# A change to a kernel

A Trainium2 kernel in Tile. Each change is traced through the code before it is run; then its result is given, and at the end why.

## The inputs

From the reference program:

~~~python
D_MODEL = 2048
BATCH = 1
SEQ = 256
DEPTH = 2
D_MIX = D_MODEL
HEAD_DIM = 128
D_ATTN = D_MIX // 2
D_GMLP = D_MIX - D_ATTN
N_HEADS = D_ATTN // HEAD_DIM
GMLP_GROUP = 128
N_GMLP_GROUPS = D_GMLP // GMLP_GROUP
CHUNK = 128
DILATED_PATTERNS = ((128, 1), (512, 4), (2048, 16))
BLK = 64
ROPE_THETA = 10000.0
D_FF = -(-(8 * D_MODEL) // (3 * 256)) * 256
D_IN = 3 * D_ATTN + 2 * D_GMLP
EPS = 1e-6
NEG = -1e30
kernel_name = "hybrid_dilated_attn_gmlp_encoder"
_drawn_inputs = setup_inputs
def setup_inputs(seed: int = 0) -> dict:
    key = jax.random.key(seed)
    ks = jax.random.split(key, 14)
    f32 = jnp.float32
    nrm = lambda k, shape, scale: jax.random.normal(k, shape, f32) * scale
    gain = lambda k, shape: 1.0 + 0.02 * jax.random.normal(k, shape, f32)
    return {
        "x": jax.random.normal(ks[0], (BATCH, SEQ, D_MODEL), f32),
        "norm1_g": gain(ks[1], (DEPTH, D_MODEL)),
        "w_in": nrm(ks[2], (DEPTH, D_MODEL, D_IN), D_MODEL ** -0.5),
        "gmlp_ln_g": gain(ks[3], (DEPTH, D_GMLP)),
        "w_spatial": nrm(ks[4], (DEPTH, N_GMLP_GROUPS, CHUNK, CHUNK), CHUNK ** -0.5),
        "b_spatial": gain(ks[5], (DEPTH, N_GMLP_GROUPS, CHUNK)),
        "mix_norm_attn_g": gain(ks[6], (DEPTH, D_ATTN)),
        "mix_norm_gmlp_g": gain(ks[7], (DEPTH, D_GMLP)),
        "w_out": nrm(ks[8], (DEPTH, D_MIX, D_MODEL), D_MIX ** -0.5),
        "norm2_g": gain(ks[9], (DEPTH, D_MODEL)),
        "w_gate": nrm(ks[10], (DEPTH, D_MODEL, D_FF), D_MODEL ** -0.5),
        "w_up": nrm(ks[11], (DEPTH, D_MODEL, D_FF), D_MODEL ** -0.5),
        "w_down": nrm(ks[12], (DEPTH, D_FF, D_MODEL), D_FF ** -0.5),
        "final_g": gain(ks[13], (D_MODEL,)),
    }
def setup_inputs(seed=0):
    import zlib
    import numpy as np
    out = dict(_drawn_inputs(seed))
    spreads = {}
    factors = {'gmlp_ln_g': 5.87,
     'b_spatial': 5.575,
     'mix_norm_attn_g': 3.695,
     'mix_norm_gmlp_g': 3.834,
     'norm2_g': 3.74,
     'final_g': 2.786}
    for name, (base, spread) in spreads.items():
        noise = np.random.default_rng([zlib.crc32(name.encode()), seed]).standard_normal(out[name].shape)
        drawn = base * np.exp(spread * noise) if base else spread * noise
        out[name] = __import__('jax').numpy.asarray(drawn.astype(out[name].dtype))
    for name, factor in factors.items():
        out[name] = (out[name] * factor).astype(out[name].dtype)
    return out
~~~

## The kernel

This version passes the check below.

~~~python
from contextlib import ExitStack
import concourse.bass as bass
import concourse.tile as tile
from concourse import mybir
from concourse._compat import with_exitstack
from concourse.masks import make_identity
F32 = mybir.dt.float32
F32R = mybir.dt.float32r
AF = mybir.ActivationFunctionType
ALU = mybir.AluOpType
AX = mybir.AxisListType
P = 128
D = 2048
SEQ = 256
DEPTH = 2
NT = SEQ // P
HD = 128
NH = 8
DA = NH * HD
DG = D - DA
NG = DG // P
DFF = 5632
DIN = 3 * DA + 2 * DG
NB = 512
KD = D // P
EPS = 1e-6
NEG = -1e30
SCALE = HD ** -0.5
KR = 4
GC = 2 * KD + 2 * 8
FF_PARTS = (4, 4, 3)
CH = 1024
KCH = {"tok": 2, "feat": 4}
LA_DMA = 3
LA_SPLIT = 3
START = 2
WARM = 4
PACE = 2
PACED = ("q", "k")
TAIL = 3
TERMS = ((0, 0), (0, 1), (1, 0))
W_IN = tuple(
    [("v", "tok", 2 * DA + i * NB, i) for i in range(2)]
    + [(what, "feat", c + m * 2 * P, m) for m in range(NH // 2) for what, c in (("q", 0), ("k", DA))]
    + [("gv", "tok", 3 * DA + DG + i * NB, i) for i in range(2)]
    + [("u", "tok", 3 * DA + i * NB, i) for i in range(2)]
)
def _units():
    for l in range(DEPTH):
        for what, form, col, idx in W_IN:
            yield l, "w_in", form, 0, KD, col, what, idx
        for what, row, kt in (("oa", 0, NH), ("og", DA, NG)):
            for m in range(KD // 2):
                yield l, "w_out", "feat", row, kt, m * 2 * P, what, m
        j0 = 0
        for i, nj in enumerate(FF_PARTS):
            for m in range(2 * j0, 2 * (j0 + nj)):
                yield l, "w_gate", "feat", 0, KD, m * 2 * P, "gate", m
                yield l, "w_up", "feat", 0, KD, m * 2 * P, "up", m
            form, width = ("feat", 2 * P) if l + 1 < DEPTH else ("tok", NB)
            for m in range(D // width):
                yield l, "w_down", form, j0 * NB, nj * KR, m * width, f"down{i}", m
            j0 += nj
@with_exitstack
def encoder_kernel(ctx: ExitStack, tc: tile.TileContext, x, w, ws, lng, cols, fg, cs, msk, out):
    nc = tc.nc
    PSUM = bass.MemoryType.PSUM
    cpool = ctx.enter_context(tc.tile_pool(name="const", bufs=1))
    xpool = ctx.enter_context(tc.tile_pool(name="x", bufs=5))
    hpool = ctx.enter_context(tc.tile_pool(name="h", bufs=4))
    mpool = ctx.enter_context(tc.tile_pool(name="mf", bufs=5))
    rawp = ctx.enter_context(tc.tile_pool(name="raw", bufs=4))
    hip = ctx.enter_context(tc.tile_pool(name="hi", bufs=4))
    lop = ctx.enter_context(tc.tile_pool(name="lo", bufs=4))
    s4p = ctx.enter_context(tc.tile_pool(name="s4", bufs=4))
    s2p = ctx.enter_context(tc.tile_pool(name="s2", bufs=2))
    smp = ctx.enter_context(tc.tile_pool(name="small", bufs=4))
    mmp = ctx.enter_context(tc.tile_pool(name="mm", bufs=2, space=PSUM))
    sdp = ctx.enter_context(tc.tile_pool(name="sd", bufs=4, space=PSUM))
    ctx.enter_context(tc.manual_schedule())
    ident = cpool.tile([P, P], F32, name="ident")
    make_identity(nc, ident)
    ones = cpool.tile([P, P], F32, name="ones")
    nc.vector.memset(ones, 1.0)
    mhalf = cpool.tile([P, 1], F32, name="mhalf")
    nc.vector.memset(mhalf, -0.5)
    early = cpool.tile([P, 1], F32, name="early")
    nc.scalar.activation(out=early, in_=ones[:, :1], func=AF.Copy)
    warm = sdp.tile([P, P], F32, tag="sd", name="warm")
    for _ in range(WARM):
        nc.tensor.matmul(warm, lhsT=ident, rhs=ident, start=True, stop=True)
    xt = [xpool.tile([P, KR, SEQ], F32, tag="x", name=f"xt_{b}") for b in range(KD // KR)]
    colt = cpool.tile([P, DEPTH * (GC + NG)], F32, name="colt")
    cst = cpool.tile([P, 2, SEQ], F32, name="cst")
    mskt = cpool.tile([P, NT, SEQ], F32, name="mskt")
    csr = cpool.tile([P, 2, SEQ], F32, name="csr")
    def load_x(k0, k1):
        b = k0 // KR
        nc.sync.dma_start(out=xt[b][:, k0 - b * KR:k1 - b * KR, :], in_=x[:, k0:k1, :])
    def xpair(m):
        return xt[m // 2][:, 2 * (m % 2):2 * (m % 2) + 2, :]
    def gcol(l, which, k):
        return colt[:, l * GC + {"n1": 0, "a": KD, "g": KD + 8, "n2": KD + 16}[which] + k:][:, 0:1]
    def bcol(l, g):
        c = DEPTH * GC + l * NG + g
        return colt[:, c:c + 1]
    tasks = []
    state = {"slot": 0, "seq": 0, "pace": 0}
    def spawn(gen, delay=0, cost=1, rank=1):
        state["seq"] += 1
        tasks.append([state["slot"] + delay, (rank, state["seq"]), gen, cost])
    def step(task):
        try:
            n = next(task[2])
            task[0] = state["slot"] + (n or 0)
        except StopIteration:
            tasks.remove(task)
    busy = lambda: units[chunks[state["slot"]][0]][6] in PACED
    def run_side(limit=2):
        done = 0
        for task in sorted(tasks, key=lambda z: z[1]):
            if done >= limit:
                break
            if task[0] <= state["slot"]:
                if task[3] > 1:
                    if state["slot"] < state["pace"]:
                        continue
                    state["pace"] = state["slot"] + (PACE if busy() else 1)
                step(task)
                done += task[3]
    def force(cond):
        while not cond():
            assert tasks, "nothing left to run"
            step(min(tasks, key=lambda z: (z[0], z[1])))
    class KTiles:
        def __init__(self, pool, tag, name):
            self.t = pool.tile([P, KR, 2, SEQ], F32R, tag=tag, name=name)
            self.ready = [False] * KR
        def part(self, hl, k, t):
            return self.t[:, k, hl, t * P:(t + 1) * P]
    def put_split(kt, k, src, g):
        hi = kt.t[:, k, 0, :]
        nc.scalar.activation(out=hi, in_=src, func=AF.Copy, scale=g)
        nc.vector.scalar_tensor_tensor(
            out=kt.t[:, k, 1, :], in0=src, scalar=g, in1=hi.bitcast(F32), op0=ALU.mult, op1=ALU.subtract
        )
        kt.ready[k] = True
    def put_split2(kt, k, src):
        hi = kt.t[:, k:k + 2, 0, :]
        nc.scalar.activation(out=hi, in_=src, func=AF.Copy)
        nc.vector.tensor_tensor(out=kt.t[:, k:k + 2, 1, :], in0=src, in1=hi.bitcast(F32), op=ALU.subtract)
        kt.ready[k] = kt.ready[k + 1] = True
    def split_evac(dst, src):
        hi, lo = (dst[:, i].rearrange("p a b -> p (a b)") for i in range(2))
        nc.scalar.activation(out=hi, in_=src, func=AF.Copy)
        nc.vector.tensor_tensor(out=lo, in0=src, in1=hi.bitcast(F32), op=ALU.subtract)
    def transposes(src, k, name):
        ps = sdp.tile([P, 2, NT, P], F32, tag="sd", name=name)
        for j in range(2):
            for t in range(NT):
                nc.tensor.transpose(ps[:, j, t, :], src[:, t, (k + j) * P:(k + j + 1) * P], ident)
        return ps
    def rstd_of(ss, n, name):
        r = smp.tile([P, NT], F32, tag="rstd", name=f"rstd_{name}", bufs=4)
        nc.vector.tensor_scalar(out=r, in0=ss, scalar1=1.0 / n, scalar2=EPS, op0=ALU.mult, op1=ALU.add)
        nc.gpsimd.tensor_tensor(out=r, in0=r, in1=mhalf.to_broadcast([P, NT]), op=ALU.pow)
        return r
    def rstd_over_features(sq, n, name):
        ps = sdp.tile([P, NT], F32, tag="sd", name=f"ss_{name}")
        for t in range(NT):
            nc.tensor.matmul(
                ps[:, t:t + 1], lhsT=sq[:, t * P:(t + 1) * P], rhs=ones[:, :1], start=True, stop=True
            )
        return rstd_of(ps, n, name)
    def to_row(r, name):
        diag = s2p.tile([P, NT, P], F32, tag="sm", name=f"diag_{name}")
        for t in range(NT):
            nc.vector.tensor_scalar(out=diag[:, t, :], in0=ident, scalar1=r[:, t:t + 1], scalar2=None, op0=ALU.mult)
        yield 1
        ps = sdp.tile([P, SEQ], F32, tag="sd", name=f"row_{name}")
        nc.tensor.matmul(ps, lhsT=ones, rhs=diag.rearrange("p t q -> p (t q)"), start=True, stop=True)
        row = smp.tile([P, SEQ], F32, tag="rb", name=f"rb_{name}", bufs=1)
        nc.scalar.activation(out=row, in_=ps, func=AF.Copy)
        return row
    class Norm:
        def __init__(self, l, which):
            self.l, self.which = l, which
            self.acc = s2p.tile([P, 2, SEQ], F32, tag="acc", name=f"acc_{which}_{l}", bufs=1)
            self.blocks = [None] * (KD // KR)
            self.n = 0
            self.rstd = self.rb = None
        def put(self, m):
            l, w = self.l, self.which
            b, k = divmod(2 * m, KR)
            if self.blocks[b] is None:
                self.blocks[b] = KTiles(hpool, "h", f"h_{w}_{l}_{b}")
            for j in range(2):
                put_split(self.blocks[b], k + j, xt[b][:, k + j, :], gcol(l, w, 2 * m + j))
        def square(self, m):
            assert m == self.n
            if m == 0:
                nc.scalar.activation(out=self.acc, in_=xpair(m), func=AF.Square)
            else:
                sq = s2p.tile([P, 2, SEQ], F32, tag="junk", name=f"sq_{self.which}_{self.l}_{m}", bufs=1)
                nc.scalar.activation(out=sq, in_=xpair(m), func=AF.Square)
                nc.gpsimd.tensor_tensor(out=self.acc, in0=self.acc, in1=sq, op=ALU.add)
            self.n += 1
        def finish(self):
            name = f"{self.which}_{self.l}"
            a0 = self.acc[:, 0, :]
            nc.vector.tensor_tensor(out=a0, in0=a0, in1=self.acc[:, 1, :], op=ALU.add)
            yield 1
            self.rstd = rstd_over_features(a0, D, name)
            yield 1
            self.rb = yield from to_row(self.rstd, name)
        def pair(self, m):
            self.square(m)
            yield 1
            self.put(m)
            if self.n == KD // 2:
                yield from self.finish()
        def early(self, m, wait):
            self.put(m)
            yield wait
            self.square(m)
            if self.n == KD // 2:
                yield 1
                yield from self.finish()
        def scale(self, t):
            force(lambda: self.rstd is not None)
            return self.rstd[:, t:t + 1]
        def row(self):
            force(lambda: self.rb is not None)
            return self.rb
        def lhs(self, k):
            force(lambda: self.blocks[k // KR] is not None and self.blocks[k // KR].ready[k % KR])
            return self.blocks[k // KR], k % KR
    class Mixer:
        def __init__(self, l, norm):
            self.l, self.norm = l, norm
            self.qk = {}
            self.done_heads = 0
            self.a = [None, None]
            self.g = [None, None]
            self.s2 = s2p.tile([P, SEQ], F32, tag="s2a", name=f"s2a_{l}", bufs=1)
            self.o = None
            self.ssg = smp.tile([P, NT, 2], F32, tag="ssg", name=f"ssg_{l}")
            self.v = [None, None]
            self.u = [None, None]
            self.gv = None
            self.csr = False
            self.gv_ready = False
        def load(self):
            l = self.l
            self.lng = s4p.tile([P, DG], F32, tag="s4", name=f"lng_{l}")
            self.ws = s4p.tile([P, NG, P], F32, tag="s4", name=f"ws_{l}")
            nc.sync.dma_start(out=self.ws, in_=ws[l])
            nc.sync.dma_start(out=self.lng, in_=lng[l:l + 1, :].to_broadcast([P, DG]))
            yield 0
        def rope(self, name, m, ps):
            s = s2p.tile([P, 2, SEQ], F32, tag="rp", name=f"s_{name}_{self.l}_{m}", bufs=3)
            nc.scalar.activation(out=s, in_=ps[:, :, SEQ:], func=AF.Copy)
            nc.vector.tensor_tensor(out=s, in0=ps[:, :, :SEQ], in1=s, op=ALU.add)
            spawn(self.turn(name, m, s), rank=0)
        def turn(self, name, m, s):
            while self.norm.rb is None:
                yield 1
            if not self.csr:
                nc.vector.tensor_tensor(
                    out=csr, in0=cst, in1=self.norm.rb.rearrange("p (a t) -> p a t", a=1).to_broadcast([P, 2, SEQ]), op=ALU.mult
                )
                self.csr = True
            a = s2p.tile([P, 2, SEQ], F32, tag="rp", name=f"ra_{name}_{self.l}_{m}", bufs=3)
            b = s2p.tile([P, 2, SEQ], F32, tag="rp", name=f"rb_{name}_{self.l}_{m}", bufs=3)
            cos, sin = csr[:, 0:1, :], csr[:, 1:2, :]
            nc.gpsimd.tensor_tensor(out=a, in0=s, in1=cos.to_broadcast([P, 2, SEQ]), op=ALU.mult)
            h = HD // 2
            for to, of in ((slice(0, h), slice(h, HD)), (slice(h, HD), slice(0, h))):
                nc.vector.tensor_tensor(out=b[to], in0=s[of], in1=sin[of].to_broadcast([h, 2, SEQ]), op=ALU.mult)
            yield 1
            nc.gpsimd.tensor_tensor(out=a, in0=a, in1=b, op=ALU.add)
            yield 1
            dst = s4p.tile([P, 2, 2, SEQ], F32R, tag="s4", name=f"{name}T_{self.l}_{m}")
            split_evac(dst, a.rearrange("p f t -> p (f t)"))
            self.qk[name, m] = dst
            if name == "k":
                for f in range(2):
                    spawn(self.head(2 * m + f), delay=2, cost=2)
        def value(self, half, ps):
            while self.norm.rstd is None:
                yield 1
            v = mpool.tile([P, 2, NT, NB], F32R, tag="mf", name=f"v_{self.l}_{half}")
            if half == 0:
                self.o = mpool.tile([P, NH, SEQ], F32, tag="mf", name=f"o_{self.l}")
            for t in range(NT):
                nc.scalar.activation(out=v[:, 0, t, :], in_=ps[:, t], func=AF.Copy, scale=self.norm.scale(t))
                nc.vector.scalar_tensor_tensor(
                    out=v[:, 1, t, :], in0=ps[:, t], scalar=self.norm.scale(t), in1=v[:, 0, t, :].bitcast(F32),
                    op0=ALU.mult, op1=ALU.subtract,
                )
                yield 1
            self.v[half] = v
        def head(self, h):
            l = self.l
            m, f = divmod(h, 2)
            half, hh = divmod(h, 4)
            q, k = self.qk["q", m], self.qk["k", m]
            sp = sdp.tile([P, NT, SEQ], F32, tag="sd", name=f"sp_{l}_{h}")
            for t in range(NT):
                for n, (a, b) in enumerate(TERMS):
                    nc.tensor.matmul(
                        sp[:, t, :], lhsT=q[:, a, f, t * P:(t + 1) * P], rhs=k[:, b, f, :],
                        start=(n == 0), stop=(n == len(TERMS) - 1),
                    )
            sm = s2p.tile([P, NT, SEQ], F32, tag="sm", name=f"sm_{l}_{h}")
            nc.vector.scalar_tensor_tensor(
                out=sm.rearrange("p t k -> p (t k)"), in0=sp.rearrange("p t k -> p (t k)"), scalar=SCALE,
                in1=mskt.rearrange("p t k -> p (t k)"), op0=ALU.mult, op1=ALU.add,
            )
            mx = smp.tile([P, NT], F32, tag="mx", name=f"mx_{l}_{h}")
            nc.vector.tensor_reduce(out=mx, in_=sm, axis=AX.X, op=ALU.max, negate=True)
            den = smp.tile([P, NT], F32, tag="den", name=f"den_{l}_{h}")
            for t in range(NT):
                nc.scalar.activation(
                    out=sm[:, t, :], in_=sm[:, t, :], func=AF.Exp, bias=mx[:, t:t + 1], accum_out=den[:, t:t + 1]
                )
            rden = smp.tile([P, NT], F32, tag="rden", name=f"rden_{l}_{h}")
            nc.vector.reciprocal(out=rden, in_=den)
            for t in range(NT):
                nc.vector.tensor_scalar(
                    out=sm[:, t, :], in0=sm[:, t, :], scalar1=rden[:, t:t + 1], scalar2=None, op0=ALU.mult
                )
            yield 3
            pt = sdp.tile([P, NT, NT, P], F32, tag="sd", name=f"ptp_{l}_{h}")
            for c in range(NT):
                for t in range(NT):
                    nc.tensor.transpose(pt[:, c, t, :], sm[:, t, c * P:(c + 1) * P], ident)
            pT = s2p.tile([P, 2, NT, SEQ], F32R, tag="pT", name=f"pT_{l}_{h}")
            split_evac(pT, pt.rearrange("p c t q -> p (c t q)"))
            yield 2
            while self.v[half] is None:
                yield 1
            v = self.v[half]
            op = sdp.tile([P, SEQ], F32, tag="sd", name=f"op_{l}_{h}")
            for c in range(NT):
                for n, (a, b) in enumerate(TERMS):
                    nc.tensor.matmul(
                        op, lhsT=v[:, a, c, hh * HD:(hh + 1) * HD], rhs=pT[:, b, c, :],
                        start=(c == 0 and n == 0), stop=(c == NT - 1 and n == len(TERMS) - 1),
                    )
            nc.scalar.activation(out=self.o[:, h, :], in_=op, func=AF.Copy, scale=gcol(l, "a", h))
            if self.done_heads == 0:
                nc.scalar.activation(out=self.s2, in_=op, func=AF.Square)
            else:
                sq = s2p.tile([P, SEQ], F32, tag="junk", name=f"sqa_{l}_{h}", bufs=1)
                nc.scalar.activation(out=sq, in_=op, func=AF.Square)
                nc.vector.tensor_tensor(out=self.s2, in0=self.s2, in1=sq, op=ALU.add)
            self.done_heads += 1
            if self.done_heads == NH:
                yield 2
                r = rstd_over_features(self.s2, DA, f"a_{l}")
                yield 1
                r = yield from to_row(r, f"a_{l}")
                for b in range(2):
                    self.a[b] = KTiles(mpool, "mf", f"a_{l}_{b}")
                    for k in range(0, KR, 2):
                        yield 1
                        src = self.o[:, b * KR + k:b * KR + k + 2, :]
                        nc.vector.tensor_tensor(
                            out=src, in0=src, in1=r.rearrange("p (a t) -> p a t", a=1).to_broadcast([P, 2, SEQ]), op=ALU.mult
                        )
                        put_split2(self.a[b], k, src)
        def gate_v(self, half, ps):
            if self.gv is None:
                self.gv = mpool.tile([P, NT, DG], F32, tag="mf", name=f"gv_{self.l}")
                self.bn = smp.tile([P, NT, 2, 6], F32, tag="bn", name=f"bn_{self.l}", bufs=1)
            for t in range(NT):
                dst = self.gv[:, t, half * NB:(half + 1) * NB]
                nc.scalar.activation(out=dst, in_=ps[:, t], func=AF.Gelu, scale=self.norm.scale(t))
                nc.vector.bn_stats(out=self.bn[:, t, half, :], in_=dst)
            if half == 1:
                spawn(self.layernorm())
        def layernorm(self):
            l = self.l
            mv = smp.tile([P, NT, 2], F32, tag="mv", name=f"mv_{l}", bufs=1)
            for t in range(NT):
                nc.vector.bn_aggr(out=mv[:, t, :], in_=self.bn[:, t])
            ve = smp.tile([P, NT], F32, tag="ve", name=f"ve_{l}", bufs=1)
            nc.vector.tensor_scalar(out=ve, in0=mv[:, :, 1], scalar1=EPS, scalar2=None, op0=ALU.add)
            r = smp.tile([P, NT], F32, tag="lnr", name=f"lnr_{l}", bufs=1)
            nc.gpsimd.tensor_tensor(out=r, in0=ve, in1=mhalf.to_broadcast([P, NT]), op=ALU.pow)
            yield 1
            for t in range(NT):
                nc.vector.tensor_scalar(
                    out=self.gv[:, t, :], in0=self.gv[:, t, :], scalar1=mv[:, t, 0:1], scalar2=r[:, t:t + 1],
                    op0=ALU.subtract, op1=ALU.mult,
                )
                nc.vector.tensor_tensor(out=self.gv[:, t, :], in0=self.gv[:, t, :], in1=self.lng, op=ALU.mult)
                yield 1
            yield 1
            self.gv_ready = True
        def gate_u(self, half, ps):
            u = s4p.tile([P, NT, NB], F32, tag="s4", name=f"u_{self.l}_{half}")
            for t in range(NT):
                nc.scalar.activation(out=u[:, t, :], in_=ps[:, t], func=AF.Gelu, scale=self.norm.scale(t))
            spawn(self.gating(half, u))
        def gating(self, half, u):
            l = self.l
            while not self.gv_ready:
                yield 1
            for g0 in (0, 2):
                mp = sdp.tile([P, 2, NT, P], F32, tag="sd", name=f"mix_{l}_{half}_{g0}")
                for j in range(2):
                    g = half * 4 + g0 + j
                    nc.tensor.matmul(
                        mp[:, j], lhsT=self.ws[:, g, :], rhs=self.gv[:, :, g * P:(g + 1) * P], start=True, stop=True
                    )
                for j in range(2):
                    g = half * 4 + g0 + j
                    uu = u[:, :, (g0 + j) * P:(g0 + j + 1) * P]
                    nc.vector.scalar_tensor_tensor(
                        out=uu, in0=mp[:, j], scalar=bcol(l, g), in1=uu, op0=ALU.add, op1=ALU.mult
                    )
                yield 1
            for t in range(NT):
                junk = s2p.tile([P, NB], F32, tag="junk", name=f"junkg_{l}_{half}_{t}", bufs=1)
                nc.scalar.activation(out=junk, in_=u[:, t, :], func=AF.Square, accum_out=self.ssg[:, t, half:half + 1])
            self.u[half] = u
            if half == 0:
                return
            tot = smp.tile([P, NT], F32, tag="totg", name=f"totg_{l}")
            nc.vector.tensor_tensor(out=tot, in0=self.ssg[:, :, 0], in1=self.ssg[:, :, 1], op=ALU.add)
            r = rstd_of(tot, DG, f"g_{l}")
            yield 1
            for b, u in enumerate(self.u):
                for t in range(NT):
                    nc.scalar.activation(out=u[:, t, :], in_=u[:, t, :], func=AF.Copy, scale=r[:, t:t + 1])
                yield 2
                kt = KTiles(mpool, "mf", f"g_{l}_{b}")
                self.g[b] = kt
                for k in (0, 2):
                    ps = transposes(u, k, f"tpg_{l}_{b}_{k}")
                    yield 1
                    for j in range(2):
                        put_split(kt, k + j, ps[:, j].rearrange("p t q -> p (t q)"), gcol(l, "g", b * KR + k + j))
        def lhs_a(self, k):
            force(lambda: self.a[k // KR] is not None and self.a[k // KR].ready[k % KR])
            return self.a[k // KR], k % KR
        def lhs_g(self, k):
            force(lambda: self.g[k // KR] is not None and self.g[k // KR].ready[k % KR])
            return self.g[k // KR], k % KR
    def add_halves(m, ps):
        xb = xpair(m)
        for i in range(2):
            nc.vector.tensor_tensor(out=xb, in0=ps[:, :, i * SEQ:(i + 1) * SEQ], in1=xb, op=ALU.add)
    class Ffn:
        def __init__(self, l, norm):
            self.l, self.norm = l, norm
            self.blocks = {}
            self.nat = None
        def scaled(self, what, m, ps):
            t = s4p.tile([P, 2, 2, SEQ], F32, tag="s4", name=f"{what}_{self.l}_{m}")
            rb = self.norm.row().rearrange("p (a t) -> p a t", a=1).to_broadcast([P, 4, SEQ])
            nc.vector.tensor_tensor(
                out=t.rearrange("p f a t -> p (f a) t"), in0=ps.rearrange("p f (a t) -> p (f a) t", a=2), in1=rb,
                op=ALU.mult,
            )
            return t
        def gate(self, m, ps):
            t = self.scaled("gt", m, ps)
            sil = s2p.tile([P, 2, SEQ], F32, tag="sm", name=f"sil_{self.l}_{m}")
            nc.vector.tensor_tensor(out=sil, in0=t[:, :, 0, :], in1=t[:, :, 1, :], op=ALU.add)
            nc.scalar.activation(out=sil, in_=sil, func=AF.Silu)
            self.sil = sil
        def up(self, m, ps):
            t = self.scaled("up", m, ps)
            ff = t[:, :, 0, :]
            nc.vector.tensor_tensor(out=ff, in0=ff, in1=t[:, :, 1, :], op=ALU.add)
            nc.vector.tensor_tensor(out=ff, in0=ff, in1=self.sil, op=ALU.mult)
            j, k = divmod(2 * m, KR)
            if j not in self.blocks:
                self.blocks[j] = KTiles(mpool, "mf", f"ff_{self.l}_{j}")
            put_split2(self.blocks[j], k, ff)
        def lhs(self, k):
            j = k // KR
            force(lambda: j in self.blocks and self.blocks[j].ready[k % KR])
            return self.blocks[j], k % KR
        def turn(self):
            self.nat = []
            for b in range(D // NB):
                nat = xpool.tile([P, NT, NB], F32, tag="x", name=f"xn_{b}")
                for t in range(NT):
                    ps = sdp.tile([P, KR, P], F32, tag="sd", name=f"tpx_{b}_{t}")
                    for k in range(KR):
                        nc.tensor.transpose(ps[:, k, :], xt[b][:, k, t * P:(t + 1) * P], ident)
                    yield 1
                    nc.scalar.activation(out=nat[:, t, :], in_=ps.rearrange("p k d -> p (k d)"), func=AF.Copy)
                self.nat.append(nat)
                yield 1
        def down(self, n, ps, ts=range(NT)):
            force(lambda: self.nat is not None and len(self.nat) > n)
            for t in ts:
                xb = self.nat[n][:, t, :]
                nc.vector.tensor_tensor(out=xb, in0=ps[:, t], in1=xb, op=ALU.add)
    class Final:
        def __init__(self, nat):
            self.nat = nat
            self.ss = smp.tile([P, NT, D // NB], F32, tag="ssx", name="ss_f", bufs=1)
            self.fg = hpool.tile([P, D], F32, tag="h", name="fg")
            nc.sync.dma_start(out=self.fg, in_=fg.to_broadcast([P, D]))
            self.pre = smp.tile([P, NT], F32, tag="pre", name="pre_f", bufs=1)
        def square(self, b, t):
            junk = s2p.tile([P, NB], F32, tag="junk", name=f"junk_f_{b}_{t}", bufs=1)
            nc.scalar.activation(
                out=junk, in_=self.nat[b][:, t, :], func=AF.Square, accum_out=self.ss[:, t, b:b + 1]
            )
        def block(self, b):
            for t in range(NT):
                self.square(b, t)
            for t in range(NT):
                xb = self.nat[b][:, t, :]
                nc.vector.tensor_tensor(out=xb, in0=xb, in1=self.fg[:, b * NB:(b + 1) * NB], op=ALU.mult)
            if b == D // NB - 2:
                tot = smp.tile([P, NT], F32, tag="tot", name="tot_f", bufs=1)
                nc.vector.tensor_reduce(out=tot, in_=self.ss[:, :, :b + 1], axis=AX.X, op=ALU.add)
                nc.vector.tensor_scalar(
                    out=self.pre, in0=tot, scalar1=1.0 / D, scalar2=EPS, op0=ALU.mult, op1=ALU.add
                )
            yield 0
        def last(self, t):
            n = D // NB - 1
            self.square(n, t)
            ms = smp.tile([P, 1], F32, tag="msf", name=f"ms_f_{t}", bufs=2)
            nc.vector.tensor_scalar(
                out=ms, in0=self.ss[:, t, n:n + 1], scalar1=1.0 / D, scalar2=self.pre[:, t:t + 1],
                op0=ALU.mult, op1=ALU.add,
            )
            r = smp.tile([P, 1], F32, tag="rf", name=f"r_f_{t}", bufs=2)
            nc.gpsimd.tensor_tensor(out=r, in0=ms, in1=mhalf, op=ALU.pow)
            for b in range(n + 1):
                sl = slice(b * NB, (b + 1) * NB)
                xb = self.nat[b][:, t, :]
                if b == n:
                    nc.vector.scalar_tensor_tensor(
                        out=xb, in0=xb, scalar=r, in1=self.fg[:, sl], op0=ALU.mult, op1=ALU.mult
                    )
                elif b == 1:
                    nc.scalar.activation(out=xb, in_=xb, func=AF.Copy, scale=r)
                else:
                    nc.vector.tensor_scalar(out=xb, in0=xb, scalar1=r, scalar2=None, op0=ALU.mult)
                nc.sync.dma_start(out=out[t * P:(t + 1) * P, sl], in_=xb)
    norms, mixers, ffns = {}, {}, {}
    final = None
    last_part = f"down{len(FF_PARTS) - 1}"
    def before(l, what, idx):
        nonlocal final
        if (what, idx) == ("v", 0):
            mixers[l] = Mixer(l, norms["n1", l])
        elif (what, idx) == ("gv", 1):
            spawn(mixers[l].load())
        elif (what, idx) == ("og", 0):
            norms["n2", l] = Norm(l, "n2")
        elif (what, idx) == ("gate", 0):
            ffns[l] = Ffn(l, norms["n2", l])
            if l + 1 == DEPTH:
                spawn(ffns[l].turn(), delay=8)
        elif (what, idx) == (last_part, 0):
            if l + 1 < DEPTH:
                norms["n1", l + 1] = Norm(l + 1, "n1")
            else:
                final = Final(ffns[l].nat)
    def lhs(l, what, idx, k):
        if what == "oa":
            return mixers[l].lhs_a(k)
        if what == "og":
            return mixers[l].lhs_g(k)
        if what in ("gate", "up"):
            return norms["n2", l].lhs(k)
        if what.startswith("down"):
            return ffns[l].lhs(sum(FF_PARTS[:int(what[4:])]) * KR + k)
        return norms["n1", l].lhs(k)
    def done(l, what, idx, ps, ts=range(NT)):
        if what in ("q", "k"):
            mixers[l].rope(what, idx, ps)
        elif what == "v":
            spawn(mixers[l].value(idx, ps), rank=0)
        elif what == "gv":
            mixers[l].gate_v(idx, ps)
        elif what == "u":
            mixers[l].gate_u(idx, ps)
        elif what in ("oa", "og"):
            add_halves(idx, ps)
            if what == "og":
                spawn(norms["n2", l].pair(idx), delay=1)
        elif what == "gate":
            ffns[l].gate(idx, ps)
        elif what == "up":
            ffns[l].up(idx, ps)
        elif l + 1 < DEPTH:
            add_halves(idx, ps)
            if what == last_part:
                spawn(norms["n1", l + 1].pair(idx), delay=1)
        else:
            ffns[l].down(idx, ps, ts)
            if what == last_part:
                if idx < D // NB - 1:
                    spawn(final.block(idx), delay=2)
                else:
                    for t in ts:
                        final.last(t)
    units = list(_units())
    chunks = [(u, k) for u, un in enumerate(units) for k in range(0, un[4], KCH[un[2]])]
    raw_t, hl_t = {}, {}
    pos = {"dma": 0, "split": 0}
    def dma_to(i):
        while pos["dma"] <= min(i, len(chunks) // 2 - 1):
            r = pos["dma"]
            t = rawp.tile([P, 2, CH], F32, tag="raw", name=f"raw_{r}")
            if r < START:
                for c in range(2):
                    nc.sync.dma_start(out=t[:, c], in_=w[r, :, c])
                    if r == 0 and c == 0:
                        load_x(2, KR)
            else:
                nc.sync.dma_start(out=t, in_=w[r])
            raw_t[r] = t
            pos["dma"] += 1
    def split_to(i):
        while pos["split"] <= min(i, len(chunks) - 1):
            c = pos["split"]
            src = raw_t[c // 2][:, c % 2]
            hi = hip.tile([P, CH], F32R, tag="hi", name=f"hi_{c}")
            lo = lop.tile([P, CH], F32R, tag="lo", name=f"lo_{c}")
            pieces = 2 if c == 0 else 1
            for p in range(pieces):
                sl = slice(p * CH // pieces, (p + 1) * CH // pieces)
                nc.scalar.activation(out=hi[:, sl], in_=src[:, sl], func=AF.Copy)
                nc.vector.tensor_tensor(out=lo[:, sl], in0=src[:, sl], in1=hi[:, sl].bitcast(F32), op=ALU.subtract)
            kc = KCH[units[chunks[c][0]][2]]
            hl_t[c] = tuple(z.rearrange("p (k n) -> p k n", k=kc) for z in (hi, lo))
            if c % 2:
                del raw_t[c // 2]
            pos["split"] += 1
    norms["n1", 0] = Norm(0, "n1")
    load_x(0, 2)
    nc.sync.dma_start(out=colt, in_=cols)
    for b in range(KD // KR):
        dma_to(b)
        if b + 1 < KD // KR:
            load_x((b + 1) * KR, (b + 2) * KR)
    nc.sync.dma_start(out=cst, in_=cs)
    nc.sync.dma_start(out=mskt, in_=msk)
    first = [norms["n1", 0].early(m, 5) for m in range(KD // 2)]
    next(first[0])
    split_to(0)
    next(first[1])
    for m, gen in enumerate(first):
        spawn(gen, delay=m + 3 if m < 2 else m - 2)
    ps, ready = None, []
    for i, (u, k0) in enumerate(chunks):
        state["slot"] = i
        l, _, form, _, kt, _, what, idx = units[u]
        dma_to(i // 2 + LA_DMA)
        split_to(i + min(LA_SPLIT, 1 + i // 2))
        if k0 == 0:
            before(l, what, idx)
            ps = mmp.tile([P, 2, NB], F32, tag="mm", name=f"mm_{u}")
            bank = [ps, mmp.tile([P, 2, NB], F32, tag="mm", name="mm_end") if u + 1 == len(units) else ps]
        acts = [lhs(l, what, idx, k0 + j) for j in range(KCH[form])]
        ready.append((k0, acts, hl_t.pop(i)))
        if i + 1 < len(chunks) and i >= len(chunks) - TAIL:
            continue
        for t in range(2):
            for k1, acts, wt in ready:
                for j, (a, ka) in enumerate(acts):
                    k = k1 + j
                    if form == "tok":
                        for n, (hl, wl) in enumerate(TERMS):
                            nc.tensor.matmul(
                                bank[t][:, t], lhsT=a.part(hl, ka, t), rhs=wt[wl][:, j, :],
                                start=(k == 0 and n == 0), stop=(k == kt - 1 and n == len(TERMS) - 1),
                            )
                        continue
                    lo_first = k == kt - 1
                    for wl in (1, 0) if lo_first else (0, 1):
                        nc.tensor.matmul(
                            ps[:, t, :SEQ if wl else 2 * SEQ], lhsT=wt[wl][:, j, t * P:(t + 1) * P],
                            rhs=a.t[:, ka, 0, :] if wl else a.t[:, ka].rearrange("p a t -> p (a t)"),
                            start=(k == 0 and wl == 0), stop=(lo_first and wl == 0),
                        )
            if i + 1 == len(chunks):
                done(l, what, idx, bank[t], (t,))
        ready.clear()
        if k0 + KCH[form] == kt and i + 1 < len(chunks):
            done(l, what, idx, ps)
        run_side()
    force(lambda: not tasks)
_NAMES = ["x", "w", "ws", "lng", "cols", "fg", "cs", "msk"]
def _stream(np, weights):
    parts = []
    for l, name, form, row, kt, col, _, _ in _units():
        kc = KCH[form]
        n = CH // kc
        a = weights[name][l, row:row + kt * P, col:col + n].reshape(kt // kc, kc, P, n)
        parts.append(a.transpose(0, 2, 1, 3).reshape(kt // kc, P, CH))
    a = np.concatenate(parts)
    return a.reshape(len(a) // 2, 2, P, CH).transpose(0, 2, 1, 3)
def _constants(np):
    pos = np.arange(SEQ, dtype=np.float32)
    inv = np.float32(10000.0) ** (-np.arange(0, HD, 2, dtype=np.float32) / np.float32(HD))
    ang = (pos[:, None] * inv[None, :].astype(np.float32)).astype(np.float32)
    cos, sin = np.cos(ang), np.sin(ang)
    cs = np.stack([np.concatenate([cos, cos], 1).T, np.concatenate([sin, -sin], 1).T], 1).astype(np.float32)
    i = np.arange(SEQ)
    d = i[None, :] - i[:, None]
    count = np.zeros((SEQ, SEQ), np.int64)
    for window, dil in ((128, 1), (512, 4), (2048, 16)):
        side = window // (2 * dil)
        count += (d % dil == 0) & (np.abs(d) // dil <= side)
    m = np.where(count > 0, np.log(np.maximum(count, 1)), NEG).astype(np.float32)
    m = m.reshape(NT, P, SEQ).transpose(1, 0, 2)
    return np.ascontiguousarray(cs), np.ascontiguousarray(m)
def kernel(x, norm1_g, w_in, gmlp_ln_g, w_spatial, b_spatial, mix_norm_attn_g, mix_norm_gmlp_g, w_out,
           norm2_g, w_gate, w_up, w_down, final_g):
    import numpy as np
    import concourse.bacc as bacc
    from concourse.bass_utils import run_bass_kernel_spmd
    f = lambda a: np.asarray(a)
    x, w_spatial, final_g = f(x), f(w_spatial), f(final_g)
    per = [np.concatenate([f(g)[l].reshape(-1, P).T for g in (norm1_g, mix_norm_attn_g, mix_norm_gmlp_g, norm2_g)], 1)
           for l in range(DEPTH)]
    per += [f(b_spatial)[l].T for l in range(DEPTH)]
    cs, msk = _constants(np)
    data = {
        "x": x.reshape(SEQ, KD, P).transpose(2, 1, 0),
        "w": _stream(np, {"w_in": f(w_in), "w_out": f(w_out), "w_gate": f(w_gate), "w_up": f(w_up), "w_down": f(w_down)}),
        "ws": w_spatial.transpose(0, 3, 1, 2),
        "lng": f(gmlp_ln_g),
        "cols": np.concatenate(per, 1),
        "fg": final_g.reshape(1, D),
        "cs": cs,
        "msk": msk,
    }
    nc = bacc.Bacc("TRN2", target_bir_lowering=False, num_devices=1)
    arrays, args = {}, []
    for name in _NAMES:
        a = np.ascontiguousarray(data[name])
        arrays[f"in_{name}"] = a
        args.append(nc.dram_tensor(f"in_{name}", a.shape, mybir.dt.from_np(a.dtype), kind="ExternalInput").ap())
    args.append(nc.dram_tensor("out_0", (SEQ, D), F32, kind="ExternalOutput").ap())
    with tile.TileContext(nc) as tc:
        encoder_kernel(tc, *args)
    r = run_bass_kernel_spmd(nc, [arrays], core_ids=[0])
    return r.results[0]["out_0"].reshape(1, SEQ, D)
~~~

## The check

Each version is built for the chip and then run in the instruction-level simulator with its race detector on. The run must end, and the outputs must be finite and agree with the reference within bounds. A version can fail by a data race, a semaphore race, a deadlock, NaN or inf, wrong values, a read of memory that it has not written, or a refusal by the build. The simulator fills memory that was never written with NaN and refuses most reads of bytes that still belong to an earlier tile. Tile gives a tile its slot at its first write; tiles of one tag take their slots in the order in which the code first writes them, while other ready work may be reordered; a deadlock over slots is found when the kernel is built.

## Change 1, to the kernel above

~~~diff
--- before.py
+++ after.py
@@ -35,7 +35,7 @@
 LA_SPLIT = 3
 START = 2
 WARM = 4
-PACE = 2
+PACE = 3
 PACED = ("q", "k")
 TAIL = 3
 TERMS = ((0, 0), (0, 1), (1, 0))
~~~

### Trace

1. The diff has one hunk. `PACE = 2` becomes `PACE = 3`. The constant is read only in `run_side`: `state["pace"] = state["slot"] + (PACE if busy() else 1)`. It delays steps of tasks with `cost=2`, which are the `head` generators. Tiles whose order against them can move are tag `s4` (4 buffers: qT, kT), `sm`, `sd`, `pT`, `rp`. No shape, operand or size changes.

2. Slot numbers for layer 0. A "tok" unit takes 16/2 = 8 chunks, a "feat" unit of w_in 16/4 = 4. So v0 is 0-7, v1 8-15, q0 16-19, k0 20-23, q1 24-27, k1 28-31, q2 32-35, k2 36-39, q3 40-43, k3 44-47, gv0 48-55.

3. Is `norm.rb` ready for the first `turn`? Generator m=7 is spawned with delay 5 and waits 5, so it squares near slot 10. `finish` and `to_row` take four more steps, ending near slot 14. q0 ends at 19, so no turn is held. Each turn then steps at the unit's last slot and the two after it. The third step writes the `s4` tile. Turns have rank 0 and precede heads within a slot.

4. Old pacing, for reference. Head 0 A (scores) at 27, head 1 A at 29, head 0 B at 31 and C at 33, head 1 B at 35 and C at 37, head 2 A at 39, head 3 A at 41. qT_2 is written at 37 and qT_3 at 45. Both come after the score matmuls that last read the tiles they replace.

5. New pacing. kT_0 is written at 25 and spawns heads 0 and 1 for slot 27.
 - 27: head 0 A, pace 30.
 - 30: head 0 B, pace 33, next 32.
 - 33: turn k1 writes kT_1 and spawns heads 2, 3 for 35; head 0 C, pace 36.
 - 36: head 1 A, pace 39, next 39.
 - 37: qT_2 is written.
 - 39: head 1 B, pace 42, next 41.
 - 41: kT_2 is written.
 - 42: head 1 C, pace 45.
 - 45: turn q3 writes qT_3, then head 2 A, pace 48.
 - 48: head 2 B; gv0 is not paced, so pace 49.
 - 49: turn k3 writes kT_3, then head 3 A.

6. Is qT_2 at 37 late enough? It takes the buffer of qT_0, whose last reader is head 1 A at 36. kT_2 at 41 replaces kT_0, also last read at 36. Both close, qT_2 by a single slot.

7. Is qT_3 at 45 late enough? The four `s4` buffers hold qT_1, kT_1, qT_2, kT_2. qT_3 needs the buffer of qT_1. Its readers are the score matmuls of heads 2 and 3 (`q, k = self.qk["q", m], self.qk["k", m]` with m = 1). Head 3 A is emitted only in slot 49, so the write in `split_evac(dst, ...)` stands ahead of the read that frees its buffer.

8. Can the tensor queue reach head 3 A while ScalarE waits? The ScalarE instruction `nc.scalar.activation(out=hi, in_=src, func=AF.Copy)` for qT_3 waits for that release, and the Trainium skill says ScalarE and VectorE queues are strict FIFO. By slot 45, `split_to(i + 3)` has emitted splits through chunk 48. The split of chunk 49 is emitted at slot 46, behind the waiting copy. The main matmuls of chunk 49 precede `run_side()` of slot 49 and therefore precede head 3 A on TensorE, whose matmuls the skill says stay in program order. They need `hi_49`.

9. A second, earlier link: head 2 A at slot 45 has its Exp on ScalarE after the qT_3 copy. Head 2 B at slot 48 transposes that `sm` on TensorE, before head 3 A. So ScalarE waits for head 3's matmuls, those stand behind head 2's transposes, and those wait for an Exp behind ScalarE's wait. The cycle is closed.

10. Could the scheduler move the copy later? Ready work may be reordered in general, which would free head 3 A since it needs nothing from qT_3. But the kernel enters `tc.manual_schedule()`, whose name points to emission order being kept; its body is not printed. This is the remaining doubt.

11. Other places. kT_3 at 49 replaces kT_1, also read by head 3 A just after it in the same slot: the same inversion. The `rp` tag has 3 buffers; with `a` of q3 held by the stalled split, the k3 turn's `b` also waits. No access loses its ordering through tracked dependencies, and no arithmetic changes, so a race or wrong values has no source here.

12. Weighing: the inversion between the qT_3 write (slot 45) and head 3's score matmuls (slot 49) is met first, in layer 0, and closes a ScalarE-TensorE cycle in emission order. The forecast is a deadlock over slots, found at the build.

Verdict before the run: it deadlocks (chance of passing: 8 in 100).

### Result

The version deadlocked.

~~~text
DeadlockException: Deadlock detected!
Tile qT_0_3_1299 (needed by I-1300, InstActivation from kernel.py::155) is waiting for a slot of tag 's4' of pool 's4' (bufs=4); all of that tag's slots are held by kT_0_1_962, kT_0_2_1191, qT_0_1_857, qT_0_2_1086.
Tile raw_28_1435 (needed by I-1436, InstDMACopy from kernel.py::625) is waiting for a slot of tag 'raw' of pool 'raw' (bufs=4); all of that tag's slots are held by raw_24_1194, raw_25_1255, raw_26_1320, raw_27_1370.
If the tiles on a line above must be live at the same time, raise bufs= for their tag or give some of them another tag.
  line 751, in kernel: with tile.TileContext(nc) as tc:
~~~

## Trying a fix

Steps 7 to 9 found this fault: qT_0_3 waits on `s4`, whose four slots hold kT_0_1, kT_0_2, qT_0_1 and qT_0_2, as the message lists. raw_28 starves behind it. Step 11's kT_3 needs the same release. Other pools have idle slots for that last pair.

~~~diff
--- before.py
+++ after.py
@@ -281,5 +281,8 @@
             nc.gpsimd.tensor_tensor(out=a, in0=a, in1=b, op=ALU.add)
             yield 1
-            dst = s4p.tile([P, 2, 2, SEQ], F32R, tag="s4", name=f"{name}T_{self.l}_{m}")
+            pool, tag = s4p, "s4"
+            if m == NH // 2 - 1:
+                pool, tag = (xpool, "x") if name == "q" else (mpool, "mf")
+            dst = pool.tile([P, 2, 2, SEQ], F32R, tag=tag, name=f"{name}T_{self.l}_{m}")
             split_evac(dst, a.rearrange("p f t -> p (f t)"))
             self.qk[name, m] = dst
~~~

`PACE = 3` stays and no pool grows. The fifth `x` buffer idles until `xn_0`; `mf` holds v0, v1 and o, so kT_3 and then gv fill it, and a0 comes after head 3 frees v0. In `s4`, qT_2 and kT_2 still follow head 1's scores at 36, and ws and lng come after head 5's. The risk is a recounted slot being off, or a later inversion; both look unlikely. Chance of passing: 88 in 100.

The patched version passed the check.

The run confirms that the patched version builds and agrees with the reference; it was not run on a chip. The patch cures the fault: `PACE = 3` stays and no order is added. It gives up idle slots: layer 0's qT_3 takes the fifth `x` buffer, and kT_3 takes an `mf` buffer. The try's statement that kT_3 and then gv fill `mf` was too strict: head 3 reads v0 for the last time in slot 54, before gv's first write in slot 55, so v1, o, kT_3 and gv are the tiles still in use then. Moving qT_3 without kT_3 was not tried, so the need for the second move is unproven. No further place shows the inversion.

## Why change 1 failed

The rule comes from the check's text: a tile gets its slot at its first write, so the last reader of the outgoing tile must be able to run without waiting for that write. Before the change, `PACE = 2` put the score matmuls of heads 2 and 3 at slots 39 and 41, ahead of the q3 turn's write at 45. The order of the steps was the only protection.

On a chip. The build stops while the instructions are being ordered, so no program exists and nothing reaches a chip.

The trace in hindsight. The forecast was right. Step 7 decided it and steps 8 and 9 closed the ScalarE to TensorE cycle; the recount of slots 27 to 49 agrees with all three. Step 10 left the unprinted body of `manual_schedule` as a doubt; the result shows that no reordering rescued the copy. Step 1's list of tags is incomplete: the heads' steps also use `mf`, `junk`, `mx`, `den` and `rden`, none of which is in the message. The kT_3 inversion and the `rp` wait in step 11 are not in the message. The patched version moves both tiles of the last pair out of `s4`, so it has neither `s4` inversion at the same pacing.

To carry over. When a change delays the readers of a rotating tag, list the slot of each tile's last read and of the write that reuses its buffer. If the write is emitted first, follow whether that reader stands behind the write itself or behind work that waits on the writing engine.
